# A change to a kernel

A Trainium2 kernel in raw Bass. Each change is traced through the code before it is run; then its result is given, and at the end why.

## The inputs

From the reference program:

~~~python
D_MODEL = 1024
BATCH = 1
SEQ = 256
DEPTH = 2
N_HEADS = 8
HEAD_DIM = 128
N_KV_HEADS = 2
Q_PER_KV = N_HEADS // N_KV_HEADS
ATTN_WIDTH = N_HEADS * HEAD_DIM
KV_WIDTH = N_KV_HEADS * HEAD_DIM
IDX_HEADS = 8
IDX_DIM = 64
TOPK_MAX = 256
Q_BLOCK = 128
ROPE_THETA = 500000.0
ROPE_FRACTION = 4
SSD_EXPAND = 2
SSD_INNER = SSD_EXPAND * D_MODEL
SSD_HEAD_DIM = 64
SSD_HEADS = SSD_INNER // SSD_HEAD_DIM
SSD_GROUPS = 4
SSD_HEADS_PER_GROUP = SSD_HEADS // SSD_GROUPS
SSD_STATE = 128
SSD_CONV = 4
SSD_CHUNK = 128
SSD_CONV_DIM = SSD_INNER + 2 * SSD_GROUPS * SSD_STATE
FFN_DIM = 2816
FFN_CONV = 3
NORM_EPS = 1e-6
IN_SPLITS = (ATTN_WIDTH, KV_WIDTH, KV_WIDTH, IDX_HEADS * IDX_DIM, IDX_DIM, IDX_HEADS,
             SSD_INNER, SSD_CONV_DIM, SSD_HEADS, D_MODEL, D_MODEL)
IN_COLS = (ATTN_WIDTH + 2 * KV_WIDTH + IDX_HEADS * IDX_DIM + IDX_DIM + IDX_HEADS
           + SSD_INNER + SSD_CONV_DIM + SSD_HEADS + 2 * D_MODEL)
GRID_W = 64
CTX_LEN = 256
HEAD_DIM_2 = 64
def setup_inputs(seed=0):
    out = dict(first_inputs(seed))
    for name, value in second_inputs(seed + 1).items():
        if name != "x":
            out[name + "_2"] = value
    return out
def setup_inputs(seed=0):
    import zlib
    import numpy as np
    out = dict(_drawn_inputs(seed))
    spreads = {}
    factors = {'ffn_conv_b': 2.752,
     'norm_mix_2': 2.781,
     'mla_q_norm_2': 5.552,
     'mla_kv_norm_2': 2.765,
     'gqa_q_norm_2': 8.0,
     'gqa_k_norm_2': 7.544,
     'na_rpb_2': 8.0,
     'moe_b_rg_2': 5.751,
     'moe_b_re_2': 5.723}
    for name, (base, spread) in spreads.items():
        noise = np.random.default_rng([zlib.crc32(name.encode()), seed]).standard_normal(out[name].shape)
        drawn = base * np.exp(spread * noise) if base else spread * noise
        out[name] = __import__('jax').numpy.asarray(drawn.astype(out[name].dtype))
    for name, factor in factors.items():
        out[name] = (out[name] * factor).astype(out[name].dtype)
    return out
~~~

## The kernel

This version passes the check below. Parts that the changes do not touch are left out, as marked.

~~~python
from contextlib import ExitStack
import numpy as np
import concourse.bass as bass
from concourse import mybir
F32 = mybir.dt.float32
U32 = mybir.dt.uint32
ALU = mybir.AluOpType
ACT = mybir.ActivationFunctionType
AX = mybir.AxisListType
P = 128
D = 1024
KD = D // P
SEQ = 256
TT = SEQ // P
# ... lines 15 to 17 left out
HEADS, HD, KVH = 8, 128, 2
IH, IDM = 8, 64
TOPK = min(256, SEQ // 4)
INNER, SHD, SHEADS, GROUPS, STATE = 2048, 64, 32, 4, 128
# ... lines 22 to 34 left out
HA, NOPE, ROPE, VA, QL, KVL = 8, 64, 32, 64, 384, 256
HB, KVB, HD2 = 8, 2, 64
HC = 16
NT2 = 4
GRID_W, WIN_R, WIN_C = 64, 8, 16
EXPERTS, EG, NGR, DE = 32, 8, 4, 512
CAP = 128
# ... lines 42 to 55 left out
PR = {}
# ... lines 57 to 92 left out
    rows = SEQ // GRID_W
# ... lines 94 to 101 left out
    where, cols, at = {}, [], 0
# ... lines 103 to 105 left out
        cols.append(np.ascontiguousarray(a, dtype=np.float32).reshape(P, w))
        at += w
    return np.concatenate(cols, 1), where
CONST, CONST_AT = shape_constants()
class Signal:
    def __init__(self, ctx, nc, name):
        self.sem = ctx.enter_context(nc.semaphore(name))
        self.name = name
        self.count = 0
    def mark(self, ins, by=1):
        self.count += by
        return (self, self.count)
class Buf:
    def __init__(self, t):
        self.t = t
        self.free = []
class Turn:
    def __init__(self, bufs):
        self.bufs = bufs
        self.n = 0
    def next(self):
        b = self.bufs[self.n % len(self.bufs)]
        self.n += 1
        return b
# ... lines 130 to 138 left out
def pipeline(parts, depth, aside=(), every=1):
# ... lines 140 to 152 left out
    for _ in aside:
        pass
RING = 5
class Core:
    def __init__(self, nc, ctx, A, name="", like=None, slots=None):
        self.nc, self.ctx, self.A = nc, ctx, A
# ... lines 159 to 163 left out
        self.plan, self.landings, self.taken, self.spread = [], {}, 0, []
        self.rest = []
        if like is None:
            self.waited, self.names = {}, [0]
            self.begin()
            self.slots = [ctx.enter_context(nc.sbuf_tensor(f"wslot{i}", [P, 4096], F32)) for i in range(RING)]
            self.banks = Turn([Buf(ctx.enter_context(nc.psum_tensor(f"bank{i}", [P, 512], F32))) for i in range(8)])
# ... lines 171 to 177 left out
    def sb(self, name, shape, dt=F32, ctx=None):
        self.names[0] += 1
        return (ctx or self.ctx).enter_context(self.nc.sbuf_tensor(f"{name}_{self.names[0]}", shape, dt))
    def turn(self, ctx, name, n, shape, dt=F32):
        return Turn([Buf(self.sb(f"{name}{i}", shape, dt, ctx)) for i in range(n)])
    def begin(self):
        self.stretch = self.nc.Block()
        self.block = self.stretch.__enter__()
# ... lines 186 to 193 left out
        at, shape = CONST_AT[name]
# ... lines 195 to 210 left out
        for due in self.due(eng, (sig, sig.count) if sig.count else None, *deps):
# ... lines 212 to 214 left out
        for _ in range(len(self.rest) if most is None else min(most, len(self.rest))):
# ... lines 216 to 220 left out
        marks = [(s, s.count) for s in [self.pe, self.dve, self.act, self.pool] + self.moved.bufs if s.count]
        self.settled = marks
        @self.block.tensor
        def _(e):
            for due in self.due(e, *marks):
                e.wait_ge(*due)
        @self.block.vector
        def _(e):
            for due in self.due(e, *marks):
                e.wait_ge(*due)
        @self.block.scalar
        def _(e):
            for due in self.due(e, *marks):
                e.wait_ge(*due)
        @self.block.gpsimd
        def _(e):
            for due in self.due(e, *marks):
                e.wait_ge(*due)
# ... lines 239 to 281 left out
        _, kc, n, _, _, _ = parts[0]
# ... lines 283 to 320 left out
    def tokens_out(self, tiles, xT, n_tiles, deps, use, cols=None):
        banks = [self.banks.next() for _ in range(n_tiles)]
        done = [None] * n_tiles
# ... lines 324 to 344 left out
    def features_out(self, key, xT, width, deps, use, extra=None):
        i, w, landed = self.take(key)
        kc, n = w.shape[1], w.shape[2]
        mark = None
# ... lines 349 to 364 left out
        junk, st = ctx_bufs
# ... lines 366 to 377 left out
        def _(v):
            for due in self.due(v, self.m1):
                v.wait_ge(*due)
            self.m2 = self.dve.mark(v.reciprocal(s.t[:, 2:3], s.t[:, 1:2]).then_inc(self.dve.sem, 1))
# ... lines 382 to 385 left out
        def _(v):
            for due in self.due(v, m, *deps):
                v.wait_ge(*due)
            self.m3 = self.dve.mark(v.tensor_scalar(dst, src, inv, None, ALU.mult).then_inc(self.dve.sem, 1))
        s.free = [self.m3]
# ... lines 391 to 403 left out
        b.free = [use(b.t, m)]
# ... lines 405 to 408 left out
            def _(act):
                for due in self.due(act, *deps):
                    act.wait_ge(*due)
                self.mc = self.act.mark(act.activation(dst, src, ACT.Copy).then_inc(self.act.sem, 1))
        else:
            @self.block.vector
            def _(v):
                for due in self.due(v, *deps):
                    v.wait_ge(*due)
                self.mc = self.dve.mark(v.tensor_copy(dst, src).then_inc(self.dve.sem, 1))
        return self.mc
    def rope(self, w, src, dst, cos, sin, interleaved, *deps):
        h, rot = src.shape[1], src.shape[2]
        a, b = w["ropea"].next(), w["ropeb"].next()
        at = a.t[:, 0:h * rot].rearrange("p (h r) -> p h r", h=h)
# ... lines 424 to 430 left out
        (s1, s2), (b1, b2), (n1, n2) = halves(src), halves(bt), halves(sinb)
        @self.block.vector
        def _(v):
            for due in self.due(v, *deps, *a.free, *b.free):
                v.wait_ge(*due)
            self.dve.mark(v.tensor_tensor(at, src, cosb, ALU.mult).then_inc(self.dve.sem, 1))
            self.dve.mark(v.tensor_tensor(b1, s2, n1, ALU.mult).then_inc(self.dve.sem, 1))
            for due in self.due(v, self.dve.mark(v.tensor_tensor(b2, s1, n2, ALU.mult).then_inc(self.dve.sem, 1))):
                v.wait_ge(*due)
# ... lines 440 to 451 stand in the diff
                pe.wait_ge(*due)
            self.ma = self.pe.mark(pe.matmul(b.t[:, 0:nk], q, k, start=True, stop=True).then_inc(self.pe.sem, 1))
        ready = self.ma
        b.free = None
        yield
        s, st = w["prob"].next(), w["stat"].next()
# ... lines 458 to 530 stand in the diff
        w["junk"] = K.turn(ctx, "junk", 1, [P, width])
    if rows:
        w["xn"] = K.turn(ctx, "xn", rows, [P, D])
# ... lines 534 to 536 left out
def plan_first(K, l):
    A = K.A
# ... lines 539 to 547 left out
        K.plan_tile(("ga", l, n), win, 0, KD, COL["ga"] + 512 * n, 512)
# ... lines 549 to 574 left out
def rows_to_hT(K, w, x, tiles, hT, scale_cols, shift_cols, deps):
    out = []
    for t in tiles:
        xn = w["xn"].next()
        m = K.norm_rows(w, x(t), xn.t[:, :], D, *deps, *xn.free)
        for h in range(2):
            def use(bank, mk):
                for j in range(4):
                    k = 4 * h + j
                    dst, src = hT[:, k, t * P:(t + 1) * P], bank[:, j * P:(j + 1) * P]
                    @K.block.vector
                    def _(v):
                        for due in K.due(v, mk, *deps):
                            v.wait_ge(*due)
                        if shift_cols is None:
                            K.mh = K.dve.mark(v.tensor_scalar(dst, src, scale_cols(k, t), None, ALU.mult).then_inc(K.dve.sem, 1))
# ... lines 591 to 597 left out
    return out
def first_attention(K, l, hT, hdeps, acc):
    block = K.block
# ... lines 601 to 608 stand in the diff
        vt = K.sb("vt", [P, TT, KVH * HD], ctx=ctx)
        qiT = K.sb("qiT", [P, IH // 2, SEQ], ctx=ctx)
        kiT = K.sb("kiT", [P, SEQ], ctx=ctx)
        wi = K.sb("wi", [P, TT, IH], ctx=ctx)
        score = K.sb("score", [P, TT, SEQ], ctx=ctx)
        left = K.sb("left", [P, TT, SEQ], ctx=ctx)
        top8 = K.sb("top8", [P, TT, 8], ctx=ctx)
        oT = K.sb("oT", [P, HEADS, SEQ], ctx=ctx)
        gate = K.sb("gate", [P, TT, D], ctx=ctx)
        relu = K.turn(ctx, "relu", 2, [P, SEQ])
        xT = lambda k, t: hT[:, k, t * P:(t + 1) * P]
        ready = []
        def rotated(heads, cos, sin, rot, width, put, extra=None):
            def use(t, bank, mk):
                b = tok.next()
                c = K.copy(1, b.t[:, 0:bank.shape[1]], bank, mk, *b.free)
                d3 = b.t[:, 0:heads * width].rearrange("p (h d) -> p h d", h=heads)[:, :, 0:rot]
                m = K.rope(w, d3, d3, K.c(cos)[:, t, :], K.c(sin)[:, t, :], False, mk, c)
                b.free = [put(t, b.t, m)]
# ... lines 628 to 638 stand in the diff
            return put
        def put_kv(t, rows, m):
            mv = K.copy(1, vt[:, t, :], rows[:, 256:512], m)
            def use(bank, mk):
                mm = K.copy(0, kT[:, :, t * P:(t + 1) * P], bank[:, 0:256].rearrange("p (h t) -> p h t", h=2), mk)
                ready.append(mm)
                return mm
            ready.append(mv)
            last = K.transposed([rows[:, h * P:(h + 1) * P] for h in range(2)], use, m)[0]
            put_kv.also = mv
            return last
        def use_kv(t, bank, mk):
# ... lines 651 to 654 left out
            last = put_kv(t, b.t, m)
# ... lines 656 to 658 left out
        def use_ki(t, bank, mk):
# ... lines 660 to 665 left out
            def use(bk, mk2):
                mm = K.copy(0, kiT[:, t * P:(t + 1) * P], bk[:, 0:P], mk2)
                scored.append(mm)
                return mm
            scored.append(c2)
# ... lines 671 to 678 stand in the diff
        for t in range(TT):
            for h in range(IH):
                b = K.banks.next()
                r = relu.next()
                p0 = 64 * (h % 2)
                @block.tensor
                def _(pe):
                    for due in K.due(pe, *scored, *b.free):
                        pe.wait_ge(*due)
                    K.mx = K.pe.mark(pe.matmul(b.t[:, 0:SEQ], qiT[p0:p0 + 64, h // 2, t * P:(t + 1) * P],
                                               kiT[p0:p0 + 64, :], start=True, stop=True).then_inc(K.pe.sem, 1))
                @block.scalar
                def _(act):
                    for due in K.due(act, K.mx, *r.free):
                        act.wait_ge(*due)
                    K.my = K.act.mark(act.activation(r.t[:, :], b.t[:, 0:SEQ], ACT.Relu).then_inc(K.act.sem, 1))
# ... lines 695 to 718 left out
        for r8 in range(TOPK // 8):
            for t in range(TT):
                src = score if r8 == 0 else left
                @block.vector
                def _(v):
# ... lines 724 to 727 left out
                    last[t] = K.dve.mark(v.match_replace(left[:, t, :], top8[:, t, :], src[:, t, :], TAKEN).then_inc(K.dve.sem, 1))
        for t in range(TT):
            @block.vector
            def _(v):
                for due in K.due(v, last[t]):
                    v.wait_ge(*due)
                m = K.dve.mark(v.tensor_scalar(score[:, t, :], left[:, t, :], TAKEN * 0.5, NEG, ALU.is_gt, ALU.mult).then_inc(K.dve.sem, 1))
# ... lines 735 to 751 stand in the diff
                def _(v):
                    for due in K.due(v, mk, gm[n, t]):
# ... lines 754 to 759 left out
def first_ssd(K, l, hT, hdeps, acc, cols, rows, silu_c, modrows):
    block = K.block
    with ExitStack() as ctx:
# ... lines 763 to 768 left out
        xT = lambda k, t: hT[:, k, t * P:(t + 1) * P]
# ... lines 770 to 808 left out
            def _(act):
                for due in K.due(act, K.mf, (K.dve, K.dve.count)):
                    act.wait_ge(*due)
                K.me = K.act.mark(act.activation(d(W3), d(CS), ACT.Ln).then_inc(K.act.sem, 1))
# ... lines 813 to 852 left out
            def _(v):
                for due in K.due(v, K.me):
                    v.wait_ge(*due)
                K.md = K.dve.mark(v.tensor_tensor(d(W2), d(W2), d(DTV), ALU.mult).then_inc(K.dve.sem, 1))
# ... lines 857 to 904 left out
        sets = Turn([Buf({n: K.sb(f"{n}{i}", shape, ctx=ctx) for n, shape in (
            ("xs", [P, TT, GW]), ("xdt", [P, TT, GW]), ("zs", [P, TT, GW]), ("brow", [P, STATE]), ("xdec", [P, GW]),
            ("cbT", [P, TT, P]))}) for i in range(2)])
# ... lines 908 to 943 left out
                        def _(v):
                            K.mv = K.dve.mark(v.tensor_tensor(hv(xdec[:, :]), hv(bank[:, :]), per_head(t, W2), ALU.mult).then_inc(K.dve.sem, 1))
# ... lines 946 to 955 left out
            def _(pe):
                for due in K.due(pe, K.mb, xm["dec"], *b.free):
                    pe.wait_ge(*due)
                K.mp = K.pe.mark(pe.matmul(b.t[:, :], brow[:, :], xdec[:, :], start=True, stop=True).then_inc(K.pe.sem, 1))
# ... lines 960 to 1084 left out
        pipeline([group(g) for g in range(GROUPS)], 2, beside())
# ... lines 1086 to 1100 left out
def project_residual(K, ctx, src, keys, x, use=None):
    sT = K.sb("mergedT", [P, KD, SEQ], ctx=ctx)
    ready = []
# ... lines 1104 to 1115 left out
            def _(v):
                for due in K.due(v, mk):
                    v.wait_ge(*due)
                K.mg = K.dve.mark(v.tensor_tensor(part, part, bank, ALU.add).then_inc(K.dve.sem, 1))
# ... lines 1120 to 1122 left out
    def __init__(self, K, l, ctx, silu_c, modrows):
        self.K, self.l, self.silu_c, self.modrows = K, l, silu_c, modrows
        self.acc = K.turn(ctx, "ada", 2, [P, 512])
        self.row = K.turn(ctx, "adarow", 1, [1, 512])
    def weigh(self, j):
        pending = []
        for _ in self.weighing(j, pending):
# ... lines 1130 to 1137 left out
        K = self.K
# ... lines 1139 to 1165 left out
        K = self.K
# ... lines 1167 to 1176 left out
            def _(g):
                src = K.A["b_ada_2"][self.l, 512 * j:512 * j + 512]
                K.mb = K.move(g, r.t[:, :], src.partition_broadcast(1), *r.free)
            @K.block.vector
            def _(v):
                for due in K.due(v, K.mp, K.mb):
                    v.wait_ge(*due)
                K.mv = K.dve.mark(v.tensor_tensor(r.t[:, :], b.t[0:1, :], r.t[:, :], ALU.add).then_inc(K.dve.sem, 1))
            b.free = [K.mv]
            @K.block.gpsimd
            def _(g):
                dst = self.modrows[self.l, j // 2, s:s + 1, 512 * (j % 2):512 * (j % 2) + 512]
                K.ms = K.move(g, dst, r.t[:, :], K.mv)
# ... lines 1190 to 1192 left out
    block = K.block
# ... lines 1194 to 1199 left out
        hdeps = rows_to_hT(K, w, lambda t: x[:, t, :], range(TT), hT, lambda k, t: cols("norm_ffn", k), None,
                           [(K.dve, K.dve.count)])
        done = []
# ... lines 1203 to 1207 left out
            def _(v):
                for due in K.due(v, *pd.free):
                    v.wait_ge(*due)
                K.ms = K.dve.mark(v.memset(pd.t[:, 0:FCONV - 1], 0.0).then_inc(K.dve.sem, 1))
# ... lines 1212 to 1267 left out
    A, block = K.A, K.block
    with ExitStack() as ctx:
        hT = K.sb("h1T", [P, KD, SEQ], ctx=ctx)
# ... lines 1271 to 1274 left out
        def _(g):
            K.pm = [K.move(g, colt[:, :], A["cols1"]), K.move(g, rowt[:, :], A["rows"].partition_broadcast(P))]
            K.pc = K.move(g, silu[:, :], A["cols2"][:, PD["c"]:PD["c"] + 2 * KD])
        @block.scalar
        def _(act):
            for due in K.due(act, K.pc):
                act.wait_ge(*due)
            K.ml = K.act.mark(act.activation(silu[:, :], silu[:, :], ACT.Silu).then_inc(K.act.sem, 1))
        silu_c = (silu, K.ml)
        deps = list(xdeps) + K.pm
# ... lines 1285 to 1302 left out
def plan_second(K, l):
    A = K.A
# ... lines 1305 to 1318 left out
            K.plan_tile(("na", n), A["na_w_in_2"][0], 0, KD, 512 * n, 512)
# ... lines 1320 to 1326 left out
    block = K.block
    rows = K.sb("modr", [2 * 2 * KD, P], ctx=tmp)
    shift, gain = both[:, 0], both[:, 1]
    @block.gpsimd
    def _(g):
        src = modrows[l, MSH1:MSC1 + 1].rearrange("j s (k p) -> (j s k) p", p=P)
        K.pm = K.move(g, rows[:, :], src, *K.settled)
# ... lines 1334 to 1350 left out
def add_gated(K, ctx, x_of, keys, xT, tiles, rows, deps):
    tmp = K.turn(ctx, "gated", 2, [P, 512])
    for n, key in enumerate(keys):
        def use(i, bank, mk):
# ... lines 1355 to 1358 left out
            def _(v):
                for due in K.due(v, mk, *tm.free, *deps):
                    v.wait_ge(*due)
                m = K.dve.mark(v.tensor_tensor(tm.t[:, :], bank, rows(t)[:, 512 * n:512 * n + 512], ALU.mult).then_inc(K.dve.sem, 1))
# ... lines 1363 to 1365 left out
            tm.free = [K.mg]
            return K.mg
        K.tokens_out([key], lambda k, i: xT(k, tiles[i]), len(tiles), deps, use)
# ... lines 1369 to 1385 stand in the diff
            def use(t, bank, mk):
                b = tok.next()
                c = K.copy(1, b.t[:, 0:bank.shape[1]], bank, mk, *b.free)
# ... lines 1389 to 1399 left out
                def put(bk, mk2):
# ... lines 1401 to 1408 left out
                    return K.mv
                b.free = [K.transposed([b.t[:, j * P:(j + 1) * P] for j in range(width // P)], put, m)[0], *extra]
                return c
# ... lines 1412 to 1423 stand in the diff
                b = tok.next()
                m = c = K.copy(1, b.t[:, :], bank, mk, *b.free)
# ... lines 1426 to 1432 stand in the diff
            def use_kv(t, bank, mk):
                b = tok.next()
                rows = b.t[:, :].rearrange("p (h d) -> p h d", h=4)
                src = bank.rearrange("p (h d) -> p h d", h=4)
                c = K.copy(1, rows[:, :, 0:NOPE], src[:, :, 0:NOPE], mk, *b.free)
# ... lines 1438 to 1464 stand in the diff
        kk = K.turn(ctx, "kk", 2, [P, 2, 2, HD2])
        qT = K.sb("qbT", [P, HB // 2, NT2 * P], ctx=ctx)
        kT = K.sb("kbT", [P, KVB, NT2 * P], ctx=ctx)
        vb = K.sb("vb", [P, NT2, KVB, HD2], ctx=ctx)
        xT = lambda k, t: hT[:, k, t * P:(t + 1) * P]
        ready = []
        state = {"free": []}
        def head_norm(rows, heads, norm, t, *deps):
# ... lines 1473 to 1475 left out
            def _(v):
                for due in K.due(v, *deps, *state["free"]):
                    v.wait_ge(*due)
                m = K.dve.mark(v.tensor_tensor(s3, rows, rows, ALU.mult).then_inc(K.dve.sem, 1))
# ... lines 1480 to 1483 left out
            def _(act):
                for due in K.due(act, K.mv):
                    act.wait_ge(*due)
                K.ml = K.act.mark(act.activation(sm[:, 8:8 + heads], sm[:, 0:heads], ACT.Sqrt, bias=K.eps[:, 0:1],
                                                 scale=1.0 / HD2).then_inc(K.act.sem, 1))
            @block.vector
            def _(v):
                for due in K.due(v, K.ml):
                    v.wait_ge(*due)
                m = K.dve.mark(v.reciprocal(sm[:, 0:heads], sm[:, 8:8 + heads]).then_inc(K.dve.sem, 1))
# ... lines 1494 to 1499 left out
                K.mv = K.dve.mark(v.tensor_tensor(
                    rows, rows, rowt[:, PR[norm]:PR[norm] + HD2].unsqueeze(1).broadcast_to([P, heads, HD2]), ALU.mult).then_inc(K.dve.sem, 1))
# ... lines 1502 to 1505 left out
            return m
        def use_q(t, bank, mk):
            b = tok.next()
# ... lines 1509 to 1517 stand in the diff
        def use_kv(t, bank, mk):
            b, kd = tok.next(), kk.next()
            c = K.copy(1, b.t[:, 0:256], bank, mk, *b.free)
# ... lines 1521 to 1525 left out
            def put(bk, mk2):
                mm = K.copy(0, kT[:, :, t * P:(t + 1) * P], bk[:, 0:256].rearrange("p (h t) -> p h t", h=2), mk2)
                ready.append(mm)
                return mm
            ready.append(mv)
            b.free = [m2, mv]
# ... lines 1532 to 1547 stand in the diff
    rows_n = SEQ // GRID_W
    span_c = 2 * WIN_C - 1
    K.windows = K.nc.dram_tensor("bias_windows", [GRID_W, HC, SPAN_R, GRID_W], F32).ap()
    @K.block.gpsimd
    def _(g):
        K.spread = []
# ... lines 1554 to 1556 left out
            K.spread.append(K.move(g, K.windows[c], src))
def neighbourhood_attention(K, hT, hdeps, oT):
    block = K.block
# ... lines 1560 to 1629 stand in the diff
    xg = K.turn(ctx, "xg", 3, [CAP, D])
    xgT = K.turn(ctx, "xgT", 2, [P, KD, CAP])
    gs = K.turn(ctx, "gs", 2, [P, DE // P, CAP])
# ... lines 1633 to 1645 left out
    def widen(b):
        x, mk = got[b]
        xt = xgT.next()
        per = 512 // CAP
        ready = []
# ... lines 1651 to 1665 left out
        x.free = [K.mp]
# ... lines 1667 to 1681 left out
        xt.free = [K.mp]
# ... lines 1683 to 1687 left out
        def _(act):
            for due in K.due(act, mg, *g_.free):
                act.wait_ge(*due)
            K.ml = K.act.mark(act.activation(flat(g_), bg.t[:, 0:n], ACT.Silu).then_inc(K.act.sem, 1))
        bg.free = [K.ml]
        @block.vector
        def _(v):
            for due in K.due(v, K.ml, mu, *a_.free):
                v.wait_ge(*due)
            K.mv = K.dve.mark(v.tensor_tensor(flat(a_), flat(g_), bu.t[:, 0:n], ALU.mult).then_inc(K.dve.sem, 1))
        bu.free = g_.free = [K.mv]
# ... lines 1699 to 1703 left out
        ms = []
# ... lines 1705 to 1718 left out
        a_.free = [K.mp]
        @block.gpsimd
        def _(g):
            y.free = [K.move(g, y_dram[b * CAP:(b + 1) * CAP, :], y.t[:, :], *ms)]
# ... lines 1723 to 1736 left out
        X = K.apart(ctx, f"further{l}", 3)
# ... lines 1738 to 1747 left out
        for bank in K.banks.bufs:
            bank.free = []
def moe(K, l, streams, hT, modrows, rowt, dram):
    block, A = K.block, K.A
# ... lines 1752 to 1827 left out
                def _(g):
                    hstored.append(K.move(g, h_dram[t * P:(t + 1) * P, :], xn.t[:, :], m))
# ... lines 1830 to 2027 left out
            def _(g):
                K.mt = K.move(g, tokidx[:, :], ids_dram.rearrange("(p n) a -> p (n a)", n=nb), *scattered)
# ... lines 2030 to 2040 left out
            def _(g):
                for _, s in streams:
                    gm.append(broadcast_row(g, gate[:, s, :], MG2, s, *K.settled))
# ... lines 2044 to 2073 left out
        row = K.sb("row", [P, D], ctx=ctx)
        @K.block.gpsimd
        def _(g):
            K.ms = K.move(g, row[:, :], row_src.partition_broadcast(P), *K.settled)
# ... lines 2078 to 2082 left out
            def _(v):
                for due in K.due(v, m, rm):
                    v.wait_ge(*due)
                K.mv = K.dve.mark(v.tensor_tensor(dst[:, t, :], xn.t[:, :], row[:, :], ALU.mult).then_inc(K.dve.sem, 1))
            xn.free = [K.mv]
        K.settle()
def second_block(K, x, modrows, out):
    A, block, nc = K.A, K.block, K.nc
    with ExitStack() as ctx:
        hT = K.sb("hT", [P, KD, NT2 * P], ctx=ctx)
# ... lines 2093 to 2096 left out
        def _(g):
            K.pm = [K.move(g, colt[:, :], A["cols2"]), K.move(g, rowt[:, :], A["rows"].partition_broadcast(P)),
                    K.move(g, xc[:, :, :], A["ctx_2"].rearrange("(t p) d -> p t d", p=P))]
# ... lines 2100 to 2106 left out
        for l in range(2):
# ... lines 2108 to 2137 left out
            dram = (nc.dram_tensor(f"slot_tokens{l}", [nb * CAP, 1], U32).ap(),
                    nc.dram_tensor(f"h_rows{l}", [blocks_of(l)[0] * P, D], F32).ap(),
# ... lines 2140 to 2143 left out
        def _(g):
            for due in K.due(g, K.move(g, out.rearrange("(t p) d -> p t d", p=P), x[:, :, :], *K.settled)):
                g.wait_ge(*due)
# ... lines 2147 to 2158 left out
    rows = [f(i[n]).reshape(-1) for n in ("ssd_dt_bias", "ssd_a_log", "ssd_d", "gqa_q_norm_2", "gqa_k_norm_2")]
# ... lines 2160 to 2174 left out
        K = Core(nc, ctx, A)
# ... lines 2176 to 2183 left out
        def _(g):
            K.pm = [K.move(g, K.const[:, :], A["constants"]),
                    K.move(g, x[:, :, :], A["x"].rearrange("(t p) d -> p t d", p=P))]
        @K.block.vector
        def _(v):
            K.pm.append(K.dve.mark(v.memset(K.eps[:, :], EPS).then_inc(K.dve.sem, 1)))
# ... lines 2190 to 2212 left out
~~~

## The check

Each version is built for the chip and then run in the instruction-level simulator with its race detector on. The run must end, and the outputs must be finite and agree with the reference within bounds. A version can fail by a data race, a semaphore race, a deadlock, NaN or inf, wrong values, a read of memory that it has not written, or a refusal by the build. The simulator fills memory that was never written with NaN and refuses most reads of bytes that still belong to an earlier tile. The race detector takes semaphore waits and drains, with what follows from them, as order. Queue order serves between TensorE's matmuls and transposes, except in the row-tile case below; on another engine it does not order a compute instruction's write after an earlier compute instruction's read, whatever the distance. It also counts as data races, when nothing orders them, two engines on one PSUM bank and 32-partition quadrant, reads included; two matmuls from different row tiles of one tiling mode into one bank and quadrant; and two Pool instructions in which different Q7 cores both read or both write the same 16 partitions, the cores being counted from each operand's start partition. A wait on an engine's compute instruction covers its earlier compute instructions. Most reads of SBUF or PSUM bytes last written under another tensor's name are refused, padding included.

## Change 1, to the kernel above

~~~diff
--- before.py
+++ after.py
@@ -440,12 +440,10 @@
             self.mr = self.dve.mark(v.tensor_tensor(dst, at, bt, ALU.add).then_inc(self.dve.sem, 1))
         a.free = b.free = [self.mr]
         return self.mr
-    def attend(self, w, q, k, values, nk, scale, bias, out, deps):
-        self_ = self
+    def attend(self, w, q, k, values, nk, bias, first, put, deps):
         b = self.banks.next()
         kt = nk // P
         dv = values[0].shape[1]
-        po = out.start_partition if not callable(out.start_partition) else out.start_partition()
         @self.block.tensor
         def _(pe):
             for due in self.due(pe, *deps, *b.free):
@@ -458,73 +456,90 @@
         st.free, stfree = [], st.free
         @self.block.vector
         def _(v):
-            for due in self.due(v, ready, *stfree, *s.free, *deps):
+            for due in self.due(v, ready, *stfree, *deps):
                 v.wait_ge(*due)
             if bias is not None:
-                m = self.dve.mark(v.scalar_tensor_tensor(out=s.t[:, 0:nk], in0=b.t[:, 0:nk], scalar=scale,
-                                                         in1=bias, op0=ALU.mult, op1=ALU.add).then_inc(self.dve.sem, 1))
-                b.free = [m]
-                for due in self.due(v, m):
-                    v.wait_ge(*due)
-                self.ma = self.dve.mark(v.tensor_reduce(st.t[:, 0:1], s.t[:, 0:nk], AX.X, ALU.max, negate=True).then_inc(self.dve.sem, 1))
-            else:
-                self.ma = self.dve.mark(v.tensor_reduce(st.t[:, 0:1], b.t[:, 0:nk], AX.X, ALU.max, negate=True).then_inc(self.dve.sem, 1))
-                if scale != 1.0:
-                    for due in self.due(v, self.ma):
-                        v.wait_ge(*due)
-                    self.ma = self.dve.mark(v.tensor_scalar(st.t[:, 0:1], st.t[:, 0:1], scale, None, ALU.mult).then_inc(self.dve.sem, 1))
+                for due in self.due(v, self.dve.mark(v.tensor_tensor(b.t[:, first:nk], b.t[:, first:nk], bias, ALU.add)
+                                                     .then_inc(self.dve.sem, 1))):
+                    v.wait_ge(*due)
+            self.ma = self.dve.mark(v.tensor_reduce(st.t[:, 0:1], b.t[:, 0:nk], AX.X, ALU.max, negate=True)
+                                    .then_inc(self.dve.sem, 1))
         top = self.ma
         @self.block.scalar
         def _(act):
             for due in self.due(act, top, *s.free):
                 act.wait_ge(*due)
-            src = s.t[:, 0:nk] if bias is not None else b.t[:, 0:nk]
-            self.ma = self.act.mark(act.activation(s.t[:, 0:nk], src, ACT.Exp, bias=st.t[:, 0:1],
-                                                   scale=1.0 if bias is not None else scale,
+            self.ma = self.act.mark(act.activation(s.t[:, 0:nk], b.t[:, 0:nk], ACT.Exp, bias=st.t[:, 0:1],
                                                    accum_out=st.t[:, 1:2]).then_inc(self.act.sem, 1))
-        if bias is None:
-            b.free = [self.ma]
+        b.free = [self.ma]
         exps = self.ma
         yield
-        @self.block.vector
-        def _(v):
-            for due in self.due(v, exps):
-                v.wait_ge(*due)
-            for due in self.due(v, self.dve.mark(v.reciprocal(st.t[:, 2:3], st.t[:, 1:2]).then_inc(self.dve.sem, 1))):
-                v.wait_ge(*due)
-            self.ma = self.dve.mark(v.tensor_scalar(s.t[:, 0:nk], s.t[:, 0:nk], st.t[:, 2:3], None, ALU.mult).then_inc(self.dve.sem, 1))
-        st.free = [self.ma]
+        yield
         b2 = self.banks.next()
-        probs = self.ma
         @self.block.tensor
         def _(pe):
-            for due in self.due(pe, probs, *b2.free):
+            for due in self.due(pe, exps, *b2.free):
                 pe.wait_ge(*due)
             for i in range(kt):
                 ins = pe.transpose(b2.t[:, i * P:(i + 1) * P], s.t[:, i * P:(i + 1) * P], self.ident)
             self.ma = self.pe.mark(ins.then_inc(self.pe.sem, 1))
         turned = s.free = [self.ma]
         b2.free = None
+        pt = w["probT"].next()
+        w["turns"] += 1
+        m = self.copy(w["turns"] % 2 if w["share"] == 2 else 1, pt.t[:, 0:nk], b2.t[:, 0:nk], *turned, *pt.free)
+        b2.free = [m]
+        @self.block.vector
+        def _(v):
+            for due in self.due(v, exps):
+                v.wait_ge(*due)
+            self.ma = self.dve.mark(v.reciprocal(st.t[:, 2:3], st.t[:, 1:2]).then_inc(self.dve.sem, 1))
+        inverse = self.ma
         yield
-        pt = w["probT"].next()
-        m = self.copy(1, pt.t[:, 0:nk], b2.t[:, 0:nk], *turned, *pt.free)
-        b2.free = [m]
+        yield
         b3 = self.banks.next()
         @self.block.tensor
         def _(pe):
             for due in self.due(pe, m, *b3.free):
                 pe.wait_ge(*due)
             for i in range(kt):
-                ins = pe.matmul(b3.t[po:po + dv, 0:P], values[i], pt.t[:, i * P:(i + 1) * P],
-                                start=(i == 0), stop=(i == kt - 1))
+                ins = pe.matmul(b3.t[:, 0:dv], pt.t[:, i * P:(i + 1) * P], values[i], start=(i == 0), stop=(i == kt - 1))
             self.ma = self.pe.mark(ins.then_inc(self.pe.sem, 1))
         pt.free = [self.ma]
         summed = self.ma
-        b3.free = None
+        row, dst = put.rows()
+        @self.block.vector
+        def _(v):
+            for due in self.due(v, summed, inverse, *row.free):
+                v.wait_ge(*due)
+            self.ma = self.dve.mark(v.tensor_scalar(dst, b3.t[:, 0:dv], st.t[:, 2:3], None, ALU.mult)
+                                    .then_inc(self.dve.sem, 1))
+        st.free = b3.free = [self.ma]
         yield
-        m = self.copy(0, out, b3.t[po:po + dv, 0:P], summed)
-        b3.free = [m]
-        w["done"].append(m)
+        put.finished(self.ma)
+class HeadRows:
+    def __init__(self, K, bufs, oT, first, t, per, width, done):
+        self.K, self.bufs, self.oT, self.first, self.t = K, bufs, oT, first, t
+        self.per, self.width, self.done = per, width, done
+        self.taken, self.marks, self.row = 0, [], None
+    def rows(self):
+        if self.taken % self.per == 0:
+            self.row = self.bufs.next()
+        at = self.width * (self.taken % self.per)
+        self.taken += 1
+        return self.row, self.row.t[:, at:at + self.width]
+    def finished(self, mark):
+        K = self.K
+        self.marks.append(mark)
+        if len(self.marks) % self.per:
+            return
+        row, n, t = self.row, self.per * self.width // P, self.t
+        at = self.first + (len(self.marks) // self.per - 1) * n
+        def use(bank, mk):
+            return K.copy(0, self.oT[:, at:at + n, t * P:(t + 1) * P], bank[:, 0:n * P].rearrange("p (h t) -> p h t", h=n), mk)
+        turned, copied = K.transposed([row.t[:, j * P:(j + 1) * P] for j in range(n)], use, *self.marks)
+        row.free = [turned]
+        self.done.append(copied)
 def work_buffers(K, ctx, width=D, rows=2):
     w = {"stat": K.turn(ctx, "stat", 12, [P, 4])}
     if width:
@@ -601,8 +616,10 @@
     with ExitStack() as ctx:
         w = work_buffers(K, ctx, 0, 0)
         w["ropea"], w["ropeb"] = (K.turn(ctx, n, 2, [P, 256]) for n in ("ropea", "ropeb"))
-        w["prob"] = K.turn(ctx, "prob", 6, [P, SEQ])
-        w["probT"] = K.turn(ctx, "probT", 5, [P, SEQ])
+        w["prob"] = K.turn(ctx, "prob", 5, [P, SEQ])
+        w["probT"] = K.turn(ctx, "probT", 4, [P, SEQ])
+        w["turns"], w["share"] = 0, 2
+        orow = K.turn(ctx, "orow", 2, [P, 4 * HD])
         tok = K.turn(ctx, "tok", 4, [P, 512])
         qT = K.sb("qT", [P, HEADS, SEQ], ctx=ctx)
         kT = K.sb("kT", [P, KVH, SEQ], ctx=ctx)
@@ -628,11 +645,17 @@
                 return c
             return use
         scored = []
-        def put_heads(dst, first, ready=ready):
+        def put_heads(dst, first, ready=ready, scale=1.0):
             def put(t, rows, m):
                 def use(bank, mk):
-                    mm = K.copy(0, dst[:, first:first + 4, t * P:(t + 1) * P],
-                                bank[:, 0:512].rearrange("p (h t) -> p h t", h=4), mk)
+                    @block.vector
+                    def _(v):
+                        for due in K.due(v, mk):
+                            v.wait_ge(*due)
+                        K.mc = K.dve.mark(v.tensor_scalar(dst[:, first:first + 4, t * P:(t + 1) * P],
+                                                          bank[:, 0:512].rearrange("p (h t) -> p h t", h=4), scale, None,
+                                                          ALU.mult).then_inc(K.dve.sem, 1))
+                    mm = K.mc
                     ready.append(mm)
                     return mm
                 return K.transposed([rows[:, h * P:(h + 1) * P] for h in range(4)], use, m)[0]
@@ -671,8 +694,7 @@
             b.free = [K.transposed([b.t[:, 0:128]], use, m2)[0]]
             return c2
         K.tokens_later(("kiwi", l), xT, TT, hdeps, use_ki)
-        qs = rotated(4, "cosa", "sina", HD // 4, HD, put_heads(qT, 0)), rotated(4, "cosa", "sina", HD // 4, HD,
-                                                                               put_heads(qT, 4))
+        qs = [rotated(4, "cosa", "sina", HD // 4, HD, put_heads(qT, 4 * n, ready, HD ** -0.5)) for n in range(2)]
         K.tokens_later(("q", l, 0), xT, TT, hdeps, qs[0])
         K.flush()
         last = [None, None]
@@ -735,17 +757,17 @@
                 for due in K.due(v, m):
                     v.wait_ge(*due)
                 last[t] = K.dve.mark(v.tensor_tensor(score[:, t, :], score[:, t, :], K.c("causal")[:, t, :], ALU.add).then_inc(K.dve.sem, 1))
-        w["done"] = []
+        attended = []
         jobs = []
-        for h in range(HEADS):
-            g = h // (HEADS // KVH)
-            for t in range(TT):
-                nk = (t + 1) * P
+        for t in range(TT):
+            nk = (t + 1) * P
+            rows = HeadRows(K, orow, oT, 0, t, 4, HD, attended)
+            for h in range(HEADS):
+                g = h // (HEADS // KVH)
                 jobs.append(K.attend(w, qT[:, h, t * P:(t + 1) * P], kT[:, g, 0:nk],
-                                     [vt[:, i, g * HD:(g + 1) * HD] for i in range(t + 1)], nk, HD ** -0.5,
-                                     score[:, t, 0:nk], oT[:, h, t * P:(t + 1) * P], [last[t], *ready]))
-        pipeline(jobs, 6, K.tokens_steps(("ga", l, 1), xT, TT, hdeps, use_gate(1)), 3)
-        attended = list(w["done"])
+                                     [vt[:, i, g * HD:(g + 1) * HD] for i in range(t + 1)], nk,
+                                     score[:, t, 0:nk], 0, rows, [last[t], *ready]))
+        pipeline(jobs, 7, K.tokens_steps(("ga", l, 1), xT, TT, hdeps, use_gate(1)), 3)
         for n in range(2):
             def use(t, bank, mk):
                 @block.vector
@@ -1369,17 +1391,17 @@
 def latent_attention(K, ctx0, hT, hdeps, oT, cols):
     block = K.block
     with ExitStack() as ctx:
-        w = work_buffers(K, ctx, 384, 0)
-        w["ropea"], w["ropeb"] = (K.turn(ctx, n, 1, [P, 128]) for n in ("ropea", "ropeb"))
-        w["prob"] = K.turn(ctx, "prob", 3, [P, 512])
-        w["probT"] = K.turn(ctx, "probT", 2, [P, 512])
-        tok = K.turn(ctx, "tok", 3, [P, 384])
-        cqT = K.sb("cqT", [P, QL // P, NT2 * P], ctx=ctx)
-        ckvT = K.sb("ckvT", [P, KVL // P, NT2 * P], ctx=ctx)
-        kr = K.sb("kr", [P, NT2, ROPE], ctx=ctx)
+        w = work_buffers(K, ctx, 0, 0)
         qT = K.sb("qaT", [NOPE + ROPE, HA, NT2 * P], ctx=ctx)
         kT = K.sb("kaT", [NOPE + ROPE, HA, NT2 * P], ctx=ctx)
         va = K.sb("va", [P, NT2, HA, VA], ctx=ctx)
+        early = ExitStack()
+        w["junk"] = K.turn(early, "junk", 1, [P, 384])
+        w["ropea"], w["ropeb"] = (K.turn(early, n, 1, [P, 128]) for n in ("ropea", "ropeb"))
+        tok = K.turn(early, "tok", 4, [P, 384])
+        cqT = K.sb("cqT", [P, QL // P, NT2 * P], ctx=early)
+        ckvT = K.sb("ckvT", [P, KVL // P, NT2 * P], ctx=early)
+        kr = K.sb("kr", [P, NT2, ROPE], ctx=early)
         xT = lambda k, t: hT[:, k, t * P:(t + 1) * P]
         ready, low = [], []
         def use_low(width, norm, dst):
@@ -1412,12 +1434,17 @@
             return use
         K.tokens_out([("cq",)], xT, NT2, hdeps, use_low(QL, "q_norm", cqT))
         K.tokens_out([("ckv",)], xT, NT2, hdeps, use_low(KVL, "kv_norm", ckvT))
-        def put_heads(dst, n, t, rows, *ms):
+        def put_heads(dst, n, t, rows, scale, *ms):
             def put(bank, mk):
-                mm = K.copy(1, dst[:, 4 * n:4 * n + 4, t * P:(t + 1) * P],
-                            bank[0:96, :].rearrange("p (h t) -> p h t", h=4), mk)
-                ready.append(mm)
-                return mm
+                @block.scalar
+                def _(act):
+                    for due in K.due(act, mk):
+                        act.wait_ge(*due)
+                    K.mc = K.act.mark(act.activation(dst[:, 4 * n:4 * n + 4, t * P:(t + 1) * P],
+                                                     bank[0:96, :].rearrange("p (h t) -> p h t", h=4), ACT.Copy, scale=scale)
+                                      .then_inc(K.act.sem, 1))
+                ready.append(K.mc)
+                return K.mc
             return K.transposed([rows[:, 96 * h:96 * h + 96] for h in range(4)], put, *ms)[0]
         for n in range(2):
             def use_q(t, bank, mk):
@@ -1426,7 +1453,7 @@
                 if t >= 2:
                     part = b.t[:, :].rearrange("p (h d) -> p h d", h=4)[:, :, NOPE:96]
                     m = K.rope(w, part, part, K.c("cos2a")[:, t - 2, :], K.c("sin2a")[:, t - 2, :], True, c)
-                b.free = [put_heads(qT, n, t, b.t, m)]
+                b.free = [put_heads(qT, n, t, b.t, (NOPE + ROPE) ** -0.5, m)]
                 return c
             K.tokens_out([("qup", n)], lambda k, t: cqT[:, k, t * P:(t + 1) * P], NT2, low, use_q)
         for n in range(2):
@@ -1438,27 +1465,35 @@
                 mv = K.copy(1, va[:, t, 4 * n:4 * n + 4, :], src[:, :, NOPE:P], mk)
                 m = K.copy(0, rows[:, :, NOPE:96], kr[:, t:t + 1, :].broadcast_to([P, 4, ROPE]), *low, *b.free)
                 ready.append(mv)
-                b.free = [put_heads(kT, n, t, b.t, m, c)]
+                b.free = [put_heads(kT, n, t, b.t, 1.0, m, c)]
                 return mv
             K.tokens_out([("kvup", n)], lambda k, t: ckvT[:, k, t * P:(t + 1) * P], NT2, low, use_kv)
-        w["done"] = []
+        early.close()
+        w["prob"] = K.turn(ctx, "prob", 4, [P, 512])
+        w["probT"] = K.turn(ctx, "probT", 3, [P, 512])
+        w["turns"], w["share"] = 0, 2
+        orow = K.turn(ctx, "orow", 2, [P, 4 * VA])
+        for b in w["prob"].bufs + w["probT"].bufs + orow.bufs:
+            b.free = [(K.pe, K.pe.count), (K.act, K.act.count), (K.dve, K.dve.count)]
+        done = []
         jobs = []
-        for h in range(HA):
-            for t in range(NT2):
-                nk = 256 if t < 2 else 512
-                p0 = 64 * (h % 2)
+        for t in range(NT2):
+            nk = 256 if t < 2 else 512
+            rows = HeadRows(K, orow, oT, 0, t, 4, VA, done)
+            for h in range(HA):
                 jobs.append(K.attend(w, qT[:, h, t * P:(t + 1) * P], kT[:, h, 0:nk],
-                                     [va[:, i, h, :] for i in range(nk // P)], nk, (NOPE + ROPE) ** -0.5, None,
-                                     oT[p0:p0 + 64, h // 2, t * P:(t + 1) * P], ready))
-        pipeline(jobs, 3)
+                                     [va[:, i, h, :] for i in range(nk // P)], nk, None, 0, rows, ready))
+        pipeline(jobs, 7)
         K.settle()
 def grouped_attention(K, hT, hdeps, oT, rowt):
     block = K.block
     with ExitStack() as ctx:
         w = work_buffers(K, ctx, 0, 0)
         w["ropea"], w["ropeb"] = (K.turn(ctx, n, 1, [P, 512]) for n in ("ropea", "ropeb"))
-        w["prob"] = K.turn(ctx, "prob", 3, [P, 512])
-        w["probT"] = K.turn(ctx, "probT", 2, [P, 512])
+        w["prob"] = K.turn(ctx, "prob", 4, [P, 512])
+        w["probT"] = K.turn(ctx, "probT", 3, [P, 512])
+        w["turns"], w["share"] = 0, 2
+        orow = K.turn(ctx, "orow", 2, [P, 4 * HD2])
         sq = K.sb("sq", [P, 512], ctx=ctx)
         sm = K.sb("sm", [P, 16], ctx=ctx)
         tok = K.turn(ctx, "tok", 3, [P, 512])
@@ -1509,9 +1544,14 @@
             c = K.copy(1, b.t[:, :], bank, mk, *b.free)
             m = head_norm(b.t[:, :].rearrange("p (h d) -> p h d", h=HB), HB, "gq_norm", t, c)
             def put(bk, mk2):
-                mm = K.copy(0, qT[:, :, t * P:(t + 1) * P], bk[:, :].rearrange("p (h t) -> p h t", h=4), mk2)
-                ready.append(mm)
-                return mm
+                @block.vector
+                def _(v):
+                    for due in K.due(v, mk2):
+                        v.wait_ge(*due)
+                    K.mc = K.dve.mark(v.tensor_scalar(qT[:, :, t * P:(t + 1) * P], bk[:, :].rearrange("p (h t) -> p h t", h=4),
+                                                      HD2 ** -0.5, None, ALU.mult).then_inc(K.dve.sem, 1))
+                ready.append(K.mc)
+                return K.mc
             b.free = [K.transposed([b.t[:, j * P:(j + 1) * P] for j in range(4)], put, m)[0]]
             return c
         K.tokens_out([("gq",)], xT, NT2, hdeps, use_q)
@@ -1532,16 +1572,16 @@
             kd.free = [K.transposed([kd.t[:, g, :, :].rearrange("p a d -> p (a d)") for g in range(2)], put, m2)[0]]
             return c
         K.tokens_out([("gkv",)], xT, NT2, hdeps, use_kv)
-        w["done"] = []
+        done = []
         jobs = []
-        for h in range(HB):
-            for t in range(NT2):
-                nk = 256 if t < 2 else 512
+        for t in range(NT2):
+            nk = 256 if t < 2 else 512
+            rows = HeadRows(K, orow, oT, 4, t, 4, HD2, done)
+            for h in range(HB):
                 p0, g = 64 * (h % 2), h // (HB // KVB)
                 jobs.append(K.attend(w, qT[p0:p0 + 64, h // 2, t * P:(t + 1) * P], kT[p0:p0 + 64, g, 0:nk],
-                                     [vb[:, i, g, :] for i in range(nk // P)], nk, HD2 ** -0.5, None,
-                                     oT[p0:p0 + 64, 4 + h // 2, t * P:(t + 1) * P], ready))
-        pipeline(jobs, 3)
+                                     [vb[:, i, g, :] for i in range(nk // P)], nk, None, 0, rows, ready))
+        pipeline(jobs, 7)
         K.settle()
 SPAN_R = 2 * (SEQ // GRID_W) - 1
 def spread_bias(K):
@@ -1560,70 +1600,87 @@
     rows_n = SEQ // GRID_W
     with ExitStack() as ctx:
         w = work_buffers(K, ctx, 0, 0)
-        w["prob"] = K.turn(ctx, "prob", 3, [P, 512])
-        w["probT"] = K.turn(ctx, "probT", 2, [P, 512])
-        tok = K.turn(ctx, "tok", 3, [P, 512])
-        bias = K.turn(ctx, "bias", 3, [P, TT, 512])
+        bias = K.turn(ctx, "bias", 2, [P, 4, TT, SEQ])
         qT = K.sb("qnT", [P, HC // 2, SEQ], ctx=ctx)
         kT = K.sb("knT", [P, HC // 2, NT2 * P], ctx=ctx)
         vn = K.sb("vn", [P, NT2, HC * HD2], ctx=ctx)
-        ready = []
-        for b in bias.bufs:
+        early = ExitStack()
+        tok = K.turn(early, "tok", 4, [P, 512])
+        ready, fetched = [], {}
+        def fetch(n):
+            b, marks = bias.next(), []
+            @block.gpsimd
+            def _(g):
+                for r in range(rows_n):
+                    q0 = GRID_W * (r % 2)
+                    for i in range(4):
+                        marks.append(K.move(g, b.t[q0:q0 + GRID_W, i, r // 2, :].rearrange("p (a b) -> p a b", a=rows_n),
+                                            K.windows[:, 4 * n + i, rows_n - 1 - r:2 * rows_n - 1 - r, :],
+                                            *b.free, *K.settled, *K.spread))
+            fetched[n] = b, marks
+        def add_window(n):
+            b, marks = fetched[n]
             @block.vector
             def _(v):
-                b.free = [K.dve.mark(v.memset(b.t[:, :, 0:SEQ], 0.0).then_inc(K.dve.sem, 1))]
-        def turned(dst, n):
+                for due in K.due(v, *marks):
+                    v.wait_ge(*due)
+                for i in range(4):
+                    K.mv = K.dve.mark(v.tensor_tensor(b.t[:, i, :, :], b.t[:, i, :, :], K.c("window"), ALU.add)
+                                      .then_inc(K.dve.sem, 1))
+            fetched[n] = b, [K.mv]
+        fetch(0)
+        fetch(1)
+        def turned(dst, n, scale):
             def use(i, bank, mk):
                 b = tok.next()
                 c = K.copy(1, b.t[:, :], bank, mk, *b.free)
                 def put(bk, mk2):
-                    mm = K.copy(0, dst[:, 4 * n:4 * n + 4, i * P:(i + 1) * P],
-                                bk[:, :].rearrange("p (h t) -> p h t", h=4), mk2)
-                    ready.append(mm)
-                    return mm
+                    @block.vector
+                    def _(v):
+                        for due in K.due(v, mk2):
+                            v.wait_ge(*due)
+                        K.mc = K.dve.mark(v.tensor_scalar(dst[:, 4 * n:4 * n + 4, i * P:(i + 1) * P],
+                                                          bk[:, :].rearrange("p (h t) -> p h t", h=4), scale, None,
+                                                          ALU.mult).then_inc(K.dve.sem, 1))
+                    ready.append(K.mc)
+                    return K.mc
                 b.free = [K.transposed([b.t[:, j * P:(j + 1) * P] for j in range(4)], put, c)[0]]
                 return c
             return use
         for n in range(2):
-            K.tokens_out([("na", n)], lambda k, t: hT[:, k, (t + 2) * P:(t + 3) * P], TT, hdeps, turned(qT, n))
+            K.tokens_out([("na", n)], lambda k, t: hT[:, k, (t + 2) * P:(t + 3) * P], TT, hdeps, turned(qT, n, HD2 ** -0.5))
         for n in range(2):
-            K.tokens_out([("na", 2 + n)], lambda k, t: hT[:, k, t * P:(t + 1) * P], NT2, hdeps, turned(kT, n))
+            add_window(n)
+            K.tokens_out([("na", 2 + n)], lambda k, t: hT[:, k, t * P:(t + 1) * P], NT2, hdeps, turned(kT, n, 1.0))
         for n in range(2):
             def use_v(t, bank, mk):
                 m = K.copy(1, vn[:, t, 512 * n:512 * n + 512], bank, mk)
                 ready.append(m)
                 return m
             K.tokens_out([("na", 4 + n)], lambda k, t: hT[:, k, t * P:(t + 1) * P], NT2, hdeps, use_v)
-        w["done"] = []
-        def head(h):
-            b = bias.next()
-            marks = []
-            @block.gpsimd
-            def _(g):
-                for r in range(rows_n):
-                    src = K.windows[:, h, rows_n - 1 - r:2 * rows_n - 1 - r, :]
-                    q0 = GRID_W * (r % 2)
-                    dst = b.t[q0:q0 + GRID_W, r // 2, SEQ:2 * SEQ].rearrange("p (a b) -> p a b", a=rows_n)
-                    marks.append(K.move(g, dst, src, *b.free, *K.spread))
-            @block.vector
-            def _(v):
-                for due in K.due(v, *marks):
-                    v.wait_ge(*due)
-                K.mv = K.dve.mark(v.tensor_tensor(b.t[:, :, SEQ:2 * SEQ], b.t[:, :, SEQ:2 * SEQ], K.c("window"), ALU.add).then_inc(K.dve.sem, 1))
-            m = K.mv
+        early.close()
+        w["prob"] = K.turn(ctx, "prob", 4, [P, 512])
+        w["probT"] = K.turn(ctx, "probT", 3, [P, 512])
+        w["turns"], w["share"] = 1, 1
+        orow = [K.turn(ctx, f"orow{t}_", 2, [P, 4 * HD2]) for t in range(TT)]
+        for b in w["prob"].bufs + w["probT"].bufs + orow[0].bufs + orow[1].bufs:
+            b.free = [(K.pe, K.pe.count), (K.act, K.act.count), (K.dve, K.dve.count)]
+        done = []
+        rows = [HeadRows(K, orow[t], oT, 0, t, 4, HD2, done) for t in range(TT)]
+        def head(h, t):
+            n, i = h // 4, h % 4
+            if t == 0 and i == 0 and n >= 2:
+                add_window(n)
+            b, added = fetched[n]
             p0 = 64 * (h % 2)
-            jobs = [K.attend(w, qT[p0:p0 + 64, h // 2, t * P:(t + 1) * P], kT[p0:p0 + 64, h // 2, :],
-                             [vn[:, i, h * HD2:(h + 1) * HD2] for i in range(NT2)], 512, HD2 ** -0.5, b.t[:, t, :],
-                             oT[p0:p0 + 64, h // 2, t * P:(t + 1) * P], [*ready, m]) for t in range(TT)]
-            while jobs:
-                for j in list(jobs):
-                    try:
-                        next(j)
-                    except StopIteration:
-                        jobs.remove(j)
-                yield
-            b.free = [(K.dve, K.dve.count)]
-        pipeline([head(h) for h in range(HC)], 2)
+            yield from K.attend(w, qT[p0:p0 + 64, h // 2, t * P:(t + 1) * P], kT[p0:p0 + 64, h // 2, :],
+                                [vn[:, k, h * HD2:(h + 1) * HD2] for k in range(NT2)], 512, b.t[:, i, t, :], SEQ,
+                                rows[t], [*ready, *added])
+            if t == TT - 1 and i == 3:
+                b.free = [(K.dve, K.dve.count)]
+                if n + 2 < HC // 4:
+                    fetch(n + 2)
+        pipeline([head(h, t) for n in range(HC // 4) for t in range(TT) for h in range(4 * n, 4 * n + 4)], 7)
         K.settle()
 def run_experts(K, ctx, l, blocks, tokidx, routed, h_dram, y_dram):
     block = K.block
~~~

### Trace

1. Hunks in order.
- `attend` head: `scale` and `out` go, `first` and `put` arrive.
- `attend` body: the bias is added in place in PSUM bank `b`, and Exp reads `b`. There are two extra yields. The probT copy joins the transpose stage, and the reciprocal moves behind it. The value matmul swaps operands into `b3[:, 0:dv]`, and a `tensor_scalar` writes the row. A final `yield` precedes `put.finished(self.ma)`. New class `HeadRows`.
- `first_attention`: prob 5, probT 4, new `orow` 2×[P,512]. Scale folded into `put_heads`, t-outer job order, depth 7.
- `latent_attention`: an `early` stack, scale by ACT Copy, prob 4, probT 3, `orow` 2×[P,256], depth 7.
- `grouped_attention`: scale folded, the same buffers, depth 7.
- `neighbourhood_attention`: bias 2×[P,4,TT,SEQ], `fetch`/`add_window`, `early`, `orow` per t, depth 7.

2. Legality. `tensor_tensor(b.t[:, first:nk], b.t[:, first:nk], bias)` has one PSUM input and an fp32 PSUM output. The Trainium skill, "PSUM — Partial Sum Buffer", allows one PSUM tensor input and 4-byte writes from VectorE. The value matmul has lhsT `pt` [128 keys,128 queries] and rhs `values[i]` [128, dv], so the output [128, dv≤128] fits one bank. The bias is [P,nk] with first=0, and [P,256] against columns 256:512 with first=SEQ. Shapes agree.

3. Stages of `attend`, by resume number.
- S0: score matmul, `banks.next()`, `b.free = None`.
- S1: max and Exp; `b.free` = Exp.
- S2: empty.
- S3: `b2` transposes, copy, reciprocal.
- S4: empty.
- S5: `b3` matmul, `put.rows()`, `tensor_scalar`.
- S6: `put.finished(self.ma)`.

That is seven resumes at depth 7. The body of `pipeline` is left out, so the order within a round is not printed. The yields exist to let other jobs emit between the stages.

4. Bank ring. A round takes at most 3 banks, plus 1 for `finished`, plus the aside's banks. `b` holds `None` for one round only, and 8 banks outlast that unless the aside takes many; the aside is left out. Same-bank engine pairs: the DVE add and reduce follow `ready`, Exp waits on `top`, and the next PE write waits on `b.free`. `b2` and `b3` get their free marks in the stage that takes them. No collision follows.

5. Is prob freed in time? Job j takes `s` at S1 and sets `s.free` at S3, two rounds later. With 4 buffers job j+4 takes it four rounds later, and its Exp waits on `*s.free`. The dropped DVE wait on `s.free` matches DVE no longer writing `s`. probT: taken at S3, freed at S5; with 3 buffers the retake comes three rounds later, after `pt.free = [self.ma]`. `stat` has 12 buffers against a span of four rounds, and `st.free` is the `tensor_scalar` mark, waited as `*stfree`. All three rings hold.

6. Which mark does `put.finished(self.ma)` pass? `self.ma` lives on the shared Core and is read after the `yield`. Between job j's S5 and S6 the other six jobs emit.
- Oldest first: after j's S5 come j+2's S3, j+4's S1 and j+5's S0; the next round opens with j's S6. `self.ma` is then the PE mark of j+5's score matmul.
- Newest first: before j's S6 come S0, S1, S3 and j+1's S5, so `self.ma` is j+1's DVE `tensor_scalar`, later than j's, which covers it.

In either order the mark is not job j's own in steady state; only the newest-first order gives a covering one.

7. Oldest first, followed through. `first_attention`, t=0, jobs 0–3 fill `orow0`. Job j starts in round j, so job 3 runs S5 in round 8 and S6 in round 9. `self.marks` holds the score-matmul marks of jobs 5, 6, 7, 8, all PE. The transposes of `row.t` wait only on those. Does PE know of job 3's `tensor_scalar` some other way?
- Job 8's S0 waits on `*deps` (old marks) and `b.free` of a bank taken 8 allocations earlier, about round 5 or 6. That mark predates round 8.
- The bank for the transposes also has a free mark from about round 6.
- Job 5's S3 transposes wait on `exps`, an ACT mark that followed a DVE `top` from round 6.

None reaches the DVE write of round 8. PE reads `row.t[:, 384:512]` unordered against the DVE write to it, which is a data race, unless `transposed` adds a wait of its own; its printed uses pass only the given marks.

8. Newest first, followed through: is `self.row` the right row? `rows()` advances `self.row` when `taken % per == 0`. Job 4's S5 falls in round 9, the same round as job 3's S6. Newest first, job 4's `rows()` runs before job 3's `finished`, so `self.row` is already `orow1`, with only columns 0:128 written. `finished` would transpose all four blocks of `orow1`, not the right row: columns 128:512 have never been written under that name. Oldest first, job 3's S6 precedes job 4's S5 and `self.row` is still `orow0`. So each order fails, one by step 7 and one by this step.

9. Which order is likelier? The reference to `self.row` in `finished` works only with oldest first. The passing version's neighbourhood loop steps `for j in list(jobs)` in list order, which is also oldest first. There the aside in `first_attention` may add waits every third round, but it comes from gate marks, and four groups must all be covered there, then more in three attentions without any aside.

10. `row.free`. Oldest first, `orow0` is retaken by job 8 at round 13, after `row.free = [turned]` at round 9; that reuse is ordered.

11. `early.close()`. In `latent_attention` prob, probT and `orow` alias the freed tiles, in `neighbourhood_attention` prob does, and the `free` lists of all three carry current PE, ACT and DVE counts. Each is written before it is read: Exp, copy, `tensor_scalar`. `w["stat"]` sits below `early`. The aliasing is covered.

12. Bias. `fetch` writes all four i and four r, filling both partition halves of both t. `add_window` waits on `marks`. For n=0 the last job is index 7, which ends at round 13 and calls `fetch(2)`. Job 16 calls `add_window(2)` at round 16, so `fetched[2]` exists. `b.free` holds the DVE count past the bias adds. This comes later than step 7 anyway.

13. Numerics: scale folded into q before the bias add gives scale·qk + bias as before. `put_heads(qiT, …, scored)` keeps scale 1.0. Normalising after the value matmul uses per-query partitions, which is correct.

14. Space: the neighbourhood bias grows from 12 to 16 KiB, and latent attention offsets growth through `early`. The total cannot be formed from the printed lines, so a refusal stays possible.

15. Weighing. The stale `self.ma` read after the last `yield` leaves the PE transposes of `orow` unordered against the DVE write under oldest-first stepping, first in `first_attention` at job 3. Newest-first stepping would instead read unwritten `orow1`. The forecast is a data race.

Verdict before the run: it fails with a data race (chance of passing: 7 in 100).

### Result

The version failed with a data race.

~~~text
RaceCondition: Single-core race (core 0)
READ(orow0_49) without proper synchronization with prior op WRITE(orow0_49) which is DVE instruction #146, but this READ is only synchronized with DVE instructions through #145.
Prior Instruction I-1140 : DVE TensorScalarPtr wait:S[tensor_done]>=58 out=[dt.float32@orow0_49_set+256:[[512, 128], [1, 128]]] in=[dt.float32@bank1_set:[[512, 128], [1, 128]], dt.float32@stat2_26_set+2:[[4, 128], [1, 1]]] op0=AluOpType.mult reverse0=False op1=AluOpType.bypass reverse1=False apply_transpose=False is_tensor_scalar_addr=False is_scalar_tensor_tensor=False is_tensor_tensor_scan=False negate_second_output=False  update:S[vector_done]++1
Current Instruction I-1205 :  PE Matmult out=[dt.float32@bank7_set+256:[[512, 128], [1, 128]]] in=[dt.float32@const_1_set:[[2276, 128], [1, 128]], dt.float32@orow0_49_set+256:[[512, 128], [1, 128]]] start_tensor_calc=True stop_tensor_calc=True is_transpose=True tile_size=(128, 128) tile_position=(0, 0) 
  Fi
~~~

## Trying a fix

Steps 6 and 7 found it: `put.finished(self.ma)` passes a stale mark. The message catches job 2 first: write I-1140, DVE #146, `stat2_26`; transpose I-1205 reads `orow0_49` from column 256, covered through #145 only. Each job must keep its own mark before the last `yield`.

~~~diff
--- before.py
+++ after.py
@@ -515,7 +515,8 @@
             self.ma = self.dve.mark(v.tensor_scalar(dst, b3.t[:, 0:dv], st.t[:, 2:3], None, ALU.mult)
                                     .then_inc(self.dve.sem, 1))
-        st.free = b3.free = [self.ma]
+        scaled = self.ma
+        st.free = b3.free = [scaled]
         yield
-        put.finished(self.ma)
+        put.finished(scaled)
 class HeadRows:
     def __init__(self, K, bufs, oT, first, t, per, width, done):
~~~

`scaled` belongs to the generator, so `HeadRows` collects the four `tensor_scalar` marks of its row and the transposes wait for all of them. All four attentions share `attend`. The read of `orow0` in the message fits oldest-first stepping, so the row mix-up of step 8 should not occur. No buffer or count grows. A second fault in the later attentions, with their aliased buffers and bias fetches, remains the main risk. Chance of passing: 83 in 100.

The patched version passed the check.

The run passed, so the message's race is gone, and no second fault shows in the later attentions; the patched version was not run on a chip. The patch cures the fault: the transposes of a row now wait for its own four `tensor_scalar` writes. The mark that step 15 and the try call stale was not an old one: oldest first, it was newer than job j's own, the PE mark of job j+5's score matmul, and a wait of PE on its own count did not put the transposes behind the DVE write. The change stays whole. The pass fits oldest-first stepping, on which the read of `self.row` in `finished` still depends; `pipeline` is left out, so that read deserves a check if the stepping changes.

## Why change 1 failed

The rule comes from the Trainium skill, "Trainium Architecture — The Big Picture": engines run in parallel and are ordered only by semaphores. A wait therefore orders the row's reader behind its writer only if it uses that writer's own mark or one that covers it. A chip could otherwise transpose stale row data (not run).

Before the change the mark crossed the last `yield` in the local `summed`, and the copy that followed kept its mark in `m` before `w["done"].append(m)`. No stage read `self.ma` after a `yield` before setting it again itself.

The trace in hindsight. One count in step 6 is wrong: not all six other jobs emit between S5 and S6, since S2 and S4 are empty, and oldest first only j+2, j+4 and j+5 do, as the step's own list says. Steps 6 and 7 decided the case. Step 7 tested only round 8 and named `row.t[:, 384:512]`; its own bound, `top` from round 6, also leaves job 2's round 7 write open, and the message reports that earlier block. The round counts in steps 4 to 8, 10 and 12 rested on the left-out `pipeline`, step 7 also on the left-out `transposed`, and step 9 was a guess. The failing result settles that `transposed` adds no covering wait and that the space left open in step 14 sufficed. The pass of the patched version, which keeps `self.row`, fits oldest-first stepping, so the row mix-up of step 8 did not occur.

To carry over. When a generator stage in a pipelined raw Bass kernel hands on a completion mark after a `yield`, check that it is still the mark of the write, or one that covers that write. A shared attribute may have been set by another job in the meantime; a local saved before the `yield` still holds the right mark. Then test every write whose bytes the later read takes, not only the last one.
